# Output projection of both layers moved from split float32r products to direct fp32 matmuls, with a 64-column form for odd token tiles

A Trainium2 kernel in Tile, reviewed for correctness before it was run.

## The reference

~~~python
import math
import jax, jax.numpy as jnp
from jax import lax
import numpy as np
D_MODEL = 1024
BATCH = 1
SEQ = 1024
DEPTH = 2
GRID_W = 64
CTX_LEN = 256
HEAD_DIM = 64
A_HEADS = 8
A_KV_HEADS = 2
B_HEADS = 8
NB_KH_MAX = 8
NB_KW = 16
C_HEADS = 16
C_KV_HEADS = 2
C_WINDOW = 128
Q_BLOCK = 128
D_FF = 2816
CONV_W = 3
ROPE_THETA = 10000.0
LN_EPS = 1e-5
RMS_EPS = 1e-6
NEG = -1e30
DN_ALPHA = (2 * DEPTH) ** 0.25
DN_BETA = (8 * DEPTH) ** -0.25
N_EVEN = (DEPTH + 1) // 2
N_ODD = DEPTH // 2
A_Q = A_HEADS * HEAD_DIM
A_KV = A_KV_HEADS * HEAD_DIM
B_W = B_HEADS * HEAD_DIM
EVEN_IN = A_Q + 2 * A_KV + 3 * B_W
EVEN_MIX = A_Q + B_W
C_Q = C_HEADS * HEAD_DIM
C_KV = C_KV_HEADS * HEAD_DIM
ODD_IN = C_Q + 2 * C_KV
ODD_MIX = C_Q
kernel_name = 'hybrid_dit_gqa_natten_swa_convffn'
def layer_norm(x, g, b):
    xf = x.astype(jnp.float32)
    mu = jnp.mean(xf, -1, keepdims=True)
    var = jnp.mean(jnp.square(xf - mu), -1, keepdims=True)
    return ((xf - mu) * lax.rsqrt(var + LN_EPS) * g + b).astype(x.dtype)
def rms_norm(x, g):
    xf = x.astype(jnp.float32)
    return (xf * lax.rsqrt(jnp.mean(xf * xf, -1, keepdims=True) + RMS_EPS) * g).astype(x.dtype)
def axial_rope_tables(n_tokens):
    t = jnp.arange(n_tokens, dtype=jnp.int32)
    row = (t // GRID_W).astype(jnp.float32)
    col = (t % GRID_W).astype(jnp.float32)
    half = HEAD_DIM // 2
    inv_freq = ROPE_THETA ** (-jnp.arange(0, half, 2, dtype=jnp.float32) / half)
    ang_r = row[:, None] * inv_freq
    ang_c = col[:, None] * inv_freq
    ang = jnp.concatenate([ang_r, ang_r, ang_c, ang_c], -1)
    return jnp.cos(ang), jnp.sin(ang)
def apply_rope(x, cos, sin):
    x1, x2, x3, x4 = jnp.split(x, 4, axis=-1)
    rot = jnp.concatenate([-x2, x1, -x4, x3], -1)
    return (x * cos[None, :, None, :] + rot * sin[None, :, None, :]).astype(x.dtype)
def heads(z, n):
    return z.reshape(z.shape[0], z.shape[1], n, HEAD_DIM)
def modulate(x, shift, scale):
    return x * (1 + scale) + shift
def gqa_scores(q, k):
    return jnp.einsum('bqkgd,btkd->bkgqt', q, k).astype(jnp.float32)
def gqa_out(p, v):
    return jnp.einsum('bkgqt,btkd->bqkgd', p.astype(v.dtype), v)
def global_gqa(q_lat, k_lat, v_lat, q_ctx, k_ctx, v_ctx, ctx_out):
    B, S, H, d = q_lat.shape
    KV = k_lat.shape[2]
    G = H // KV
    scale = d ** -0.5
    k_all = jnp.concatenate([k_ctx, k_lat], 1)
    v_all = jnp.concatenate([v_ctx, v_lat], 1)
    qb = (q_lat * scale).reshape(B, S // Q_BLOCK, Q_BLOCK, KV, G, d).swapaxes(0, 1)
    def block(q):
        p = jax.nn.softmax(gqa_scores(q, k_all), axis=-1)
        return gqa_out(p, v_all)
    o = lax.map(block, qb)
    y_lat = o.swapaxes(0, 1).reshape(B, S, H * d)
    y_ctx = None
    if ctx_out:
        qc = (q_ctx * scale).reshape(B, q_ctx.shape[1], KV, G, d)
        p = jax.nn.softmax(gqa_scores(qc, k_ctx), axis=-1)
        y_ctx = gqa_out(p, v_ctx).reshape(B, q_ctx.shape[1], H * d)
    return y_lat, y_ctx
def neighbourhood_attention(q_lat, k_lat, v_lat, q_ctx, k_ctx, v_ctx, rpb, ctx_out):
    B, S, H, d = q_lat.shape
    rows = S // GRID_W
    kh = min(NB_KH_MAX, rows)
    rb = Q_BLOCK // GRID_W
    scale = d ** -0.5
    col = jnp.arange(GRID_W)
    cs = jnp.clip(col - NB_KW // 2, 0, GRID_W - NB_KW)
    kcol = cs[:, None] + jnp.arange(NB_KW)
    dcol = kcol - col[:, None]
    qb = (q_lat * scale).reshape(B, rows // rb, rb, GRID_W, H, d).swapaxes(0, 1)
    n_nb = kh * NB_KW
    def block(args):
        qblk, blk = args
        row = blk * rb + jnp.arange(rb)
        rs = jnp.clip(row - kh // 2, 0, rows - kh)
        krow = rs[:, None] + jnp.arange(kh)
        drow = krow - row[:, None]
        idx = krow[:, None, :, None] * GRID_W + kcol[None, :, None, :]
        kn = k_lat[:, idx]
        vn = v_lat[:, idx]
        bias = rpb[:, drow[:, None, :, None] + NB_KH_MAX - 1, dcol[None, :, None, :] + NB_KW - 1]
        s_nb = jnp.einsum('brwhd,brwyxhd->bhrwyx', qblk, kn).astype(jnp.float32) + bias[None]
        s_nb = s_nb.reshape(B, H, rb, GRID_W, n_nb)
        s_ctx = jnp.einsum('brwhd,bthd->bhrwt', qblk, k_ctx).astype(jnp.float32)
        p = jax.nn.softmax(jnp.concatenate([s_nb, s_ctx], -1), axis=-1)
        p_nb = p[..., :n_nb].reshape(B, H, rb, GRID_W, kh, NB_KW).astype(vn.dtype)
        p_ctx = p[..., n_nb:].astype(v_ctx.dtype)
        return (jnp.einsum('bhrwyx,brwyxhd->brwhd', p_nb, vn)
                + jnp.einsum('bhrwt,bthd->brwhd', p_ctx, v_ctx))
    o = lax.map(block, (qb, jnp.arange(rows // rb)))
    y_lat = o.swapaxes(0, 1).reshape(B, S, H * d)
    y_ctx = None
    if ctx_out:
        s = jnp.einsum('bqhd,bthd->bhqt', q_ctx * scale, k_ctx).astype(jnp.float32)
        p = jax.nn.softmax(s, axis=-1).astype(v_ctx.dtype)
        y_ctx = jnp.einsum('bhqt,bthd->bqhd', p, v_ctx).reshape(B, q_ctx.shape[1], H * d)
    return y_lat, y_ctx
def window_gqa_sink(q_lat, k_lat, v_lat, q_ctx, k_ctx, v_ctx, sink, ctx_out):
    B, S, H, d = q_lat.shape
    KV = k_lat.shape[2]
    G = H // KV
    C = k_ctx.shape[1]
    scale = d ** -0.5
    span = Q_BLOCK + 2 * C_WINDOW
    pad = ((0, 0), (C_WINDOW, C_WINDOW), (0, 0), (0, 0))
    kp = jnp.pad(k_lat, pad)
    vp = jnp.pad(v_lat, pad)
    sink5 = sink.astype(jnp.float32).reshape(1, KV, G, 1, 1)
    qb = (q_lat * scale).reshape(B, S // Q_BLOCK, Q_BLOCK, KV, G, d).swapaxes(0, 1)
    qpos = jnp.arange(Q_BLOCK)
    kpos = jnp.arange(span) - C_WINDOW
    sink_q = jnp.broadcast_to(sink5, (B, KV, G, Q_BLOCK, 1))
    def block(args):
        q, blk = args
        start = blk * Q_BLOCK
        kb = lax.dynamic_slice_in_dim(kp, start, span, axis=1)
        vb = lax.dynamic_slice_in_dim(vp, start, span, axis=1)
        abs_k = start + kpos
        valid = ((jnp.abs(kpos[None, :] - qpos[:, None]) <= C_WINDOW)
                 & ((abs_k >= 0) & (abs_k < S))[None, :])
        s_loc = jnp.where(valid, gqa_scores(q, kb), NEG)
        s_ctx = gqa_scores(q, k_ctx)
        p = jax.nn.softmax(jnp.concatenate([s_loc, s_ctx, sink_q], -1), axis=-1)
        return gqa_out(p[..., :span], vb) + gqa_out(p[..., span:span + C], v_ctx)
    o = lax.map(block, (qb, jnp.arange(S // Q_BLOCK)))
    y_lat = o.swapaxes(0, 1).reshape(B, S, H * d)
    y_ctx = None
    if ctx_out:
        qc = (q_ctx * scale).reshape(B, C, KV, G, d)
        s = jnp.concatenate([gqa_scores(qc, k_ctx), jnp.broadcast_to(sink5, (B, KV, G, C, 1))], -1)
        p = jax.nn.softmax(s, axis=-1)
        y_ctx = gqa_out(p[..., :C], v_ctx).reshape(B, C, H * d)
    return y_lat, y_ctx
def even_project(h, w_in, q_gain, k_gain):
    qa, ka, va, qb, kb, vb = jnp.split(
        h @ w_in, [A_Q, A_Q + A_KV, A_Q + 2 * A_KV, A_Q + 2 * A_KV + B_W, A_Q + 2 * A_KV + 2 * B_W], axis=-1)
    return (rms_norm(heads(qa, A_HEADS), q_gain), rms_norm(heads(ka, A_KV_HEADS), k_gain),
            heads(va, A_KV_HEADS), heads(qb, B_HEADS), heads(kb, B_HEADS), heads(vb, B_HEADS))
def even_mixer(h_lat, h_ctx, w_in, w_out, q_gain, k_gain, rpb, cos, sin, ctx_out):
    qa, ka, va, qb, kb, vb = even_project(h_lat, w_in, q_gain, k_gain)
    qa_c, ka_c, va_c, qb_c, kb_c, vb_c = even_project(h_ctx, w_in, q_gain, k_gain)
    qa = apply_rope(qa, cos, sin)
    ka = apply_rope(ka, cos, sin)
    ya, ya_c = global_gqa(qa, ka, va, qa_c, ka_c, va_c, ctx_out)
    yb, yb_c = neighbourhood_attention(qb, kb, vb, qb_c, kb_c, vb_c, rpb, ctx_out)
    y_lat = jnp.concatenate([ya, yb], -1) @ w_out
    y_ctx = (jnp.concatenate([ya_c, yb_c], -1) @ w_out) if ctx_out else None
    return y_lat, y_ctx
def odd_project(h, w_in):
    q, k, v = jnp.split(h @ w_in, [C_Q, C_Q + C_KV], axis=-1)
    return heads(q, C_HEADS), heads(k, C_KV_HEADS), heads(v, C_KV_HEADS)
def odd_mixer(h_lat, h_ctx, w_in, w_out, sink, cos, sin, ctx_out):
    q, k, v = odd_project(h_lat, w_in)
    qc, kc, vc = odd_project(h_ctx, w_in)
    q = apply_rope(q, cos, sin)
    k = apply_rope(k, cos, sin)
    y, yc = window_gqa_sink(q, k, v, qc, kc, vc, sink, ctx_out)
    return y @ w_out, ((yc @ w_out) if ctx_out else None)
def conv_ffn(h, w_up, conv_w, conv_b, w_down):
    u = h @ w_up
    L = u.shape[1]
    r = CONV_W // 2
    up = jnp.pad(u, ((0, 0), (r, r), (0, 0)))
    acc = conv_b
    for j in range(CONV_W):
        acc = acc + up[:, j:j + L] * conv_w[j]
    a, g = jnp.split(acc, 2, axis=-1)
    return (jax.nn.silu(g) * a) @ w_down
def setup_inputs(seed: int = 0) -> dict:
    key = jax.random.key(seed)
    ks = jax.random.split(key, 24)
    nrm = jax.random.normal
    f32 = jnp.float32
    return {
        'x': nrm(ks[0], (BATCH, SEQ, D_MODEL), f32),
        'c': nrm(ks[1], (BATCH, D_MODEL), f32),
        'ctx': nrm(ks[2], (BATCH, CTX_LEN, D_MODEL), f32),
        'c_ctx': nrm(ks[3], (D_MODEL,), f32),
        'ada_w': nrm(ks[4], (DEPTH, D_MODEL, 6 * D_MODEL), f32) * (0.5 * D_MODEL ** -0.5),
        'ada_b': nrm(ks[5], (DEPTH, 6 * D_MODEL), f32) * 0.02,
        'ln_g': 1.0 + 0.02 * nrm(ks[6], (DEPTH, 2, D_MODEL), f32),
        'ln_b': 0.02 * nrm(ks[7], (DEPTH, 2, D_MODEL), f32),
        'ev_w_in': nrm(ks[8], (N_EVEN, D_MODEL, EVEN_IN), f32) * D_MODEL ** -0.5,
        'ev_w_out': nrm(ks[9], (N_EVEN, EVEN_MIX, D_MODEL), f32) * (EVEN_MIX ** -0.5 * DN_BETA),
        'ev_q_gain': 1.0 + 0.02 * nrm(ks[10], (N_EVEN, HEAD_DIM), f32),
        'ev_k_gain': 1.0 + 0.02 * nrm(ks[11], (N_EVEN, HEAD_DIM), f32),
        'ev_rpb': 0.5 * nrm(ks[12], (N_EVEN, B_HEADS, 2 * NB_KH_MAX - 1, 2 * NB_KW - 1), f32),
        'od_w_in': nrm(ks[13], (N_ODD, D_MODEL, ODD_IN), f32) * D_MODEL ** -0.5,
        'od_w_out': nrm(ks[14], (N_ODD, ODD_MIX, D_MODEL), f32) * (ODD_MIX ** -0.5 * DN_BETA),
        'od_sink': nrm(ks[15], (N_ODD, C_HEADS), f32),
        'ffn_w_up': nrm(ks[16], (DEPTH, D_MODEL, 2 * D_FF), f32) * D_MODEL ** -0.5,
        'ffn_conv_w': nrm(ks[17], (DEPTH, CONV_W, 2 * D_FF), f32) * CONV_W ** -0.5,
        'ffn_conv_b': 0.02 * nrm(ks[18], (DEPTH, 2 * D_FF), f32),
        'ffn_w_down': nrm(ks[19], (DEPTH, D_FF, D_MODEL), f32) * (D_FF ** -0.5 * DN_BETA),
    }
def reference(x, c, ctx, c_ctx, ada_w, ada_b, ln_g, ln_b, ev_w_in, ev_w_out, ev_q_gain, ev_k_gain, ev_rpb,
              od_w_in, od_w_out, od_sink, ffn_w_up, ffn_conv_w, ffn_conv_b, ffn_w_down):
    S = x.shape[1]
    cos, sin = axial_rope_tables(S)
    x_lat, x_ctx = x, ctx
    for l in range(DEPTH):
        ctx_out = l < DEPTH - 1
        i = l // 2
        m_lat = [m[:, None, :] for m in jnp.split(jax.nn.silu(c) @ ada_w[l] + ada_b[l], 6, axis=-1)]
        m_ctx = jnp.split(jax.nn.silu(c_ctx) @ ada_w[l] + ada_b[l], 6, axis=-1)
        h_lat = modulate(x_lat, m_lat[0], m_lat[1])
        h_ctx = modulate(x_ctx, m_ctx[0], m_ctx[1])
        if l % 2 == 0:
            y_lat, y_ctx = even_mixer(h_lat, h_ctx, ev_w_in[i], ev_w_out[i], ev_q_gain[i], ev_k_gain[i],
                                      ev_rpb[i], cos, sin, ctx_out)
        else:
            y_lat, y_ctx = odd_mixer(h_lat, h_ctx, od_w_in[i], od_w_out[i], od_sink[i], cos, sin, ctx_out)
        x_lat = layer_norm(DN_ALPHA * x_lat + m_lat[2] * y_lat, ln_g[l, 0], ln_b[l, 0])
        f_lat = conv_ffn(modulate(x_lat, m_lat[3], m_lat[4]), ffn_w_up[l], ffn_conv_w[l], ffn_conv_b[l], ffn_w_down[l])
        x_lat = layer_norm(DN_ALPHA * x_lat + m_lat[5] * f_lat, ln_g[l, 1], ln_b[l, 1])
        if ctx_out:
            x_ctx = layer_norm(DN_ALPHA * x_ctx + m_ctx[2] * y_ctx, ln_g[l, 0], ln_b[l, 0])
            f_ctx = conv_ffn(modulate(x_ctx, m_ctx[3], m_ctx[4]), ffn_w_up[l], ffn_conv_w[l], ffn_conv_b[l], ffn_w_down[l])
            x_ctx = layer_norm(DN_ALPHA * x_ctx + m_ctx[5] * f_ctx, ln_g[l, 1], ln_b[l, 1])
    return x_lat
_drawn_inputs = setup_inputs
def setup_inputs(seed=0):
    import zlib
    import numpy as np
    out = dict(_drawn_inputs(seed))
    spreads = {}
    factors = {'ctx': 5.948,
     'ada_b': 6.028,
     'ev_q_gain': 8.0,
     'ev_k_gain': 8.0,
     'ev_rpb': 42.631,
     'od_sink': 42.365,
     'ffn_conv_b': 8.0}
    for name, (base, spread) in spreads.items():
        noise = np.random.default_rng([zlib.crc32(name.encode()), seed]).standard_normal(out[name].shape)
        drawn = base * np.exp(spread * noise) if base else spread * noise
        out[name] = __import__('jax').numpy.asarray(drawn.astype(out[name].dtype))
    for name, factor in factors.items():
        out[name] = (out[name] * factor).astype(out[name].dtype)
    return out
~~~

## The kernel before

This version passed the check below.

Parts that the change does not touch are left out, as marked.

~~~python
import math
from contextlib import ExitStack
import concourse.bass as bass
import concourse.tile as tile
from concourse import mybir
from concourse.masks import make_identity
from concourse._compat import with_exitstack
F = mybir.dt.float32
R = mybir.dt.float32r
AF = mybir.ActivationFunctionType
ALU = mybir.AluOpType
AX = mybir.AxisListType
PSUM = bass.MemoryType.PSUM
D = 1024
KT = 8
NLAT = 8
NT = 10
TLAT = 1024
TCTX = 256
TALL = 1280
HD = 64
DFF = 2816
NF = 44
ALPHA = math.sqrt(2.0)
LN_EPS = 1e-5
RMS_EPS = 1e-6
NEG = -1e30
ACTS = {
# ... lines 29 to 33 left out
ENGA = ("ADADA", "AADAD")
ORDER = [f + h for f in range(NF // 4) for h in (0, NF // 4)]
def f32(ap):
    return ap.bitcast(F)
class Kern:
# ... lines 39 to 45 left out
    def pool(self, name, bufs=1, side=None, space=None):
# ... lines 47 to 49 left out
        return self.tc.tile_pool(
            name=self.nm(name), bufs=bufs, side=side, reuse_waits="tile", **kw
        )
    def t(self, pool, shape, tag, dt=F, bufs=None):
        kw = {} if bufs is None else {"bufs": bufs}
        return pool.tile(shape, dt, tag=tag, name=self.nm(tag), **kw)
# ... lines 56 to 119 left out
    def cols_late(self, tp, ppool, rows, tag, pool=None, bufs=1, bank="small"):
# ... lines 121 to 127 left out
        def make():
            ps = self.t(ppool, [128, 512], bank)
            nc.tensor.transpose(ps[:, :n], rt[:n, :], self.ident[:n, :n])
            ct = self.t(pool or self.cst, [128, n], tag)
            nc.vector.tensor_copy(ct, ps[:, :n])
            return ct
# ... lines 134 to 140 left out
    def ada_first(self, tp, wp, pt, acc, m0):
# ... lines 142 to 154 left out
        def products(j, *qs):
            s = slice(j % 2 * 128, j % 2 * 128 + 128)
            for q in qs:
                for k in (2 * q, 2 * q + 1):
                    for c in range(4):
                        nc.tensor.matmul(
                            acc[32 * c : 32 * c + 2, s], self.cs[:, :, k],
                            wt[j, q][:, k % 2, c * 128 : (c + 1) * 128],
                            start=k == 0, stop=k == KT - 1,
                            tile_position=(0, 32 * c), skip_group_check=True,
                        )
                if q == 3:
                    ar[j] = self.t(tp, [128, 128], "ar", bufs=2)
                    nc.scalar.copy(ar[j], acc[:, s])
        def turn(j):
            ps = self.t(pt, [128, 4, 128], "tr")[:, 0]
            nc.tensor.transpose(ps, ar[j], self.ident)
            nc.vector.tensor_add(
                m0[:, :, 2 * j : 2 * j + 2],
# ... lines 174 to 178 left out
    def ada_items(self, tp, bank, jobs, W=256, nraw=1, nacc=2):
        nc, io = self.nc, self.io
        G = 1024 // W
        for l, part, vecs in jobs:
            w = io["ada_w"][l].rearrange("(k p) n -> p k n", p=128)
            for o in range(0, D, W):
# ... lines 185 to 202 left out
                for v in vecs:
                    if bank is None:
                        nc.sync.dma_start(self.d["adp"][part, :, o : o + W], acc[v])
                    else:
                        if v == vecs[0]:
                            while self.pend:
                                self.pend.pop(0)[1]()
                            br = self.t(tp, [64, W], "abr")
                            for i in range(len(vecs)):
# ... lines 212 to 247 left out
    def ada_cols(self, tp, bank, l, part):
# ... lines 249 to 264 left out
        for k in range(KT):
            n = load(k + 1) if k + 1 < KT else None
            for c in range(4):
                nc.tensor.matmul(
                    ps[32 * c : 32 * c + 2, :256], self.cs[:, :, k],
                    r[:, c * 256 : (c + 1) * 256],
                    start=(k == 0), stop=(k == KT - 1), tile_position=(0, 32 * c),
                    skip_group_check=True,
                )
            r = n
# ... lines 275 to 279 left out
    def ada_late(self, tp, bank, acc, br, l, v, part, o, W, i):
# ... lines 281 to 284 left out
        def late():
            ps = bank()
            nc.tensor.matmul(ps[:, :W], self.ones, hl[:, 0], start=True, stop=False)
            nc.tensor.matmul(ps[:, :W], self.ones, hl[:, 1], start=False, stop=True)
            nc.vector.tensor_add(br, ps[i : i + 1, :W], br)
            nc.sync.dma_start(self.d["ada"][l, v, part : part + 1, o : o + W], br)
        self.pend.append([0, late])
    def ada_sum(self, tp, bank, acc, l, v, part, o, W):
# ... lines 293 to 297 left out
        ps = bank()
        nc.tensor.matmul(ps[:, :W], self.ones, hl[:, 0], start=True, stop=False)
        nc.tensor.matmul(ps[:, :W], self.ones, hl[:, 1], start=False, stop=True)
        br = self.t(tp, [1, W], "abr", bufs=1)
        c0 = part * D + o
# ... lines 303 to 305 left out
    def mod_late(self, tp, pp, lg, lb, mods, tag, bufs=1, bank="small", eng=None):
        nc = self.nc
        eng = eng or nc.vector
        rows = [self.row128(lg), self.row128(lb)]
        for sh, sc in mods:
# ... lines 311 to 347 left out
    def build_hT(self, st, pp, xn, ab, hi, lo, bufs=2, tags=("tr", "tr"), eng=None,
                 qs=(0, 1)):
        nc = self.nc
        for q in qs:
            ps = self.t(pp, [128, 512], tags[q]).rearrange("p (j t) -> p j t", j=4)
            for j in range(4):
                k = 4 * q + j
                nc.tensor.transpose(
                    ps[:, j, :], xn[:, k * 128 : (k + 1) * 128], self.ident
                )
# ... lines 358 to 365 left out
            nc.vector.tensor_copy(h, s)
            (eng or nc.gpsimd).tensor_sub(l, s, f32(h))
    def mm3(self, ps, lh, ll, rh, rl, first, last):
        nc = self.nc
        nc.tensor.matmul(ps, lh, rh, start=first, stop=False)
        nc.tensor.matmul(ps, lh, rl, start=False, stop=False)
        nc.tensor.matmul(ps, ll, rh, start=False, stop=last)
    def prod_tok(self, pp, hT, t, ws, n, side={}):
        hi, lo, o = hT(t)
        ps = self.t(pp, [128, 512], "mm")
        for k in range(KT):
            if k in side:
                side[k]()
            self.mm3(
                ps[:, :n], hi[:, k, o : o + 128], lo[:, k, o : o + 128],
                ws[k][0][:, :n], ws[k][1][:, :n], k == 0, k == KT - 1,
            )
        return ps
    def proj_feat(self, pp, chunks, ws, evac):
        for f in range(4):
            s = slice(f * 128, (f + 1) * 128)
            for hi, lo, t0, n in chunks:
                ps = self.t(pp, [128, 512], "mm")
                for k in range(KT):
                    self.mm3(
                        ps[:, :n], ws[k][0][:, s], ws[k][1][:, s],
                        hi[:, k, :], lo[:, k, :], k == 0, k == KT - 1,
                    )
                evac(f, t0, n, ps)
    def rope(self, st, ps, nh, cos, sin, dst, ts=None, steps=(0, 1)):
        nc = self.nc
        n = nh * HD
        t1, t2 = ts or [self.t(st, [128, 512], f"rp{i}", bufs=2) for i in (1, 2)]
        cb = cos.unsqueeze(1).to_broadcast([128, nh, HD])
        if 0 in steps:
# ... lines 401 to 428 left out
    def put_T(self, st, pp, src, nh, dst, t, scale=None):
# ... lines 430 to 432 left out
        for j in range(m):
            nc.tensor.transpose(ps[:, j, :], src[:, j * 128 : (j + 1) * 128], self.ident)
        dv = dst.rearrange("j p l t -> l p j t")
        for l, v in enumerate(self.hi_lo(st, ps[:, :m], m, 128, "qst", scale)):
# ... lines 437 to 442 left out
    def l0_project(self):
# ... lines 444 to 446 left out
        H = [
# ... lines 448 to 455 left out
        def load_x(i, js=None):
            for j in js or range((4, 4, 2)[i]):
                x[i, j] = r = self.t(*((self.raw, [128, D], "raw") if i == 2 else (xp, [128, D], "x")))
                if i == 0:
# ... lines 460 to 471 left out
        def turn(i, k):
            ps = self.t(pt, [128, 4, 128], "tr")
            for j in range((4, 4, 2)[i]):
# ... lines 475 to 477 left out
                else:
                    src = x[i, j][:, k * 128 : (k + 1) * 128]
                nc.tensor.transpose(ps[:, j], src, self.ident)
            return ps
        def scaled(i, k, ps):
# ... lines 483 to 505 left out
        def split_q(j):
            r = raws.pop(j)
            for x in self.split([r[:, 0], r[:, 1]], 512):
                wq.append((x[:, 0], x[:, 1]))
# ... lines 510 to 512 left out
        def part(j, *ts):
            for t in ts:
# ... lines 515 to 517 left out
                for k in (2 * j, 2 * j + 1):
                    self.mm3(
                        psq[t], hi[:, k, o : o + 128], lo[:, k, o : o + 128],
                        *wq[k], k == 0, k == KT - 1,
# ... lines 522 to 547 left out
        def split_k(i):
            r = kraw.pop(i)
            for y in self.split([r[:, :2], r[:, 2:]], 512):
                v = y.rearrange("p a (k n) -> p a k n", n=256)
                wk.extend((v[:, 0, k], v[:, 1, k]) for k in range(2))
        E = mybir.EngineType
        engines = {E.PE, E.DVE, E.Activation, E.SP, E.Pool}
        with self.tc.manual_schedule(engines=engines), ExitStack() as e0:
# ... lines 556 to 559 left out
            def mod(j):
                turn_mod(j)
                for k in (2 * j, 2 * j + 1):
                    scaled(0, k, trs.pop(k))
            load_x(0, [0])
            load_q(0)
# ... lines 566 to 631 left out
        def bg(n):
            for x in self.pend:
                x[0] += 1
            if self.pend and self.pend[0][0] > 1:
                self.pend.pop(0)[1]()
            for _ in range(n):
                next(ada[0], None)
# ... lines 639 to 677 left out
        def done(t, ps, ev):
            if len(late) > 3:
                (late.pop(0) or int)()
            late.append(ev(t, ps))
        def tok(t, ws, n, ev, side={}):
            done(t, self.prod_tok(pp, hT, t, ws, n, side), ev)
        with self.manual_pe():
            for t in range(4):
# ... lines 686 to 717 left out
            for f in late:
                (f or int)()
        e1.close()
        self.ak = eA.enter_context(self.pool("ak", bufs=2))
# ... lines 722 to 786 left out
    def qk_pair(self, outs, q, k, qs, ks):
        for i, (x, y) in enumerate(((0, 0), (0, 1), (1, 0))):
            for a in range(2):
                r = slice(a * HD, (a + 1) * HD)
                self.nc.tensor.matmul(
                    outs[a], q[r, x, qs], k[r, y, ks], start=(i == 0), stop=(i == 2)
                )
# ... lines 794 to 817 left out
    def pipeline(self, slices, state=None, end=True):
        fifo, late, fins, size = state if state else ([], [], [], [0])
        def values(n):
            for _ in range(n):
                late.pop(0)()
        def turns(n):
            for _ in range(n):
                late.append(fifo.pop(0)())
        for loads, unit, acts, banks in slices:
            for ld in loads:
# ... lines 828 to 858 left out
    def slices(groups, hooks=()):
        out = []
        for i, (load, scores) in enumerate(groups):
            first = [g[0] for g in groups[: 3 if i == 0 else 0]]
            if i and i + 2 < len(groups):
                first = [groups[i + 2][0]]
            if i in hooks:
                first = [hooks[i]] + first
            for u in scores():
                out.append((first,) + u)
                first = []
        return out
    def pv4_banks(self, tp, pt, O, P, cols, vv, vts, dst, sp, queue):
        nc = self.nc
        m = len(cols)
        def bank(i):
            ps = self.t(pt, [128, 512], "T")
            for h in (0, 2, 1, 3):
                s = (h % 2) * 2 + h // 2
                nc.tensor.transpose(
                    ps[:, s * 128 : (s + 1) * 128],
                    P[h][:, cols[i] : cols[i] + 128], self.ident,
# ... lines 881 to 883 left out
            def late():
                for a in range(2):
                    nc.tensor.matmul(
                        O[a * HD : (a + 1) * HD], vv[:, vts[i], :],
                        pT[:, a * 256 : (a + 1) * 256], start=(i == 0), stop=(i == m - 1),
                        skip_group_check=True,
                    )
                if i == m - 1:
# ... lines 892 to 896 left out
    def pv2_banks(self, tp, pt, box, o, po, P, cols, v_of, vts, first, last, done, engs=None):
        nc = self.nc
        m = len(cols)
        def bank(i):
            n = min(2, m - i)
            ps = self.t(pt, [128, 512], "T")
            for x in range(n):
                for a in range(2):
                    s = 2 * x + a
                    nc.tensor.transpose(
                        ps[:, s * 128 : (s + 1) * 128],
                        P[a][:, cols[i + x] : cols[i + x] + 128], self.ident,
# ... lines 909 to 911 left out
            def late():
                if i == 0 and first:
                    box["O"] = self.o_half(po)
                O = box["O"][:, o : o + 128]
                for x in range(n):
                    for a in range(2):
                        s = 2 * x + a
                        nc.tensor.matmul(
                            O[a * HD : (a + 1) * HD], v_of(a, vts[i + x]),
                            pT[:, s * 128 : (s + 1) * 128],
                            start=(i + x == 0), stop=(i + x == m - 1),
                            skip_group_check=True,
                        )
                if i + 2 >= m and last:
# ... lines 926 to 930 left out
    def manual_all(self):
        E = mybir.EngineType
        return self.tc.manual_schedule(engines={E.PE, E.Activation, E.DVE})
    def attn_ab(self):
        with ExitStack() as es:
# ... lines 936 to 944 left out
            ga = self.groups_a(pools)
            sb, first, bias = self.slices_b(pools, es, eb)
            n = len(ga)
            late = []
# ... lines 949 to 957 left out
            def mod2():
                self.m2 = late[1]()
            for i, x in ((5, mods), (8, mod1), (9, mod2), (n - 6, first), (n - 4, bias)):
                ga[i] = (lambda f=ga[i][0], x=x: (x(), f()), ga[i][1])
            self.mix = (4, 10)
# ... lines 963 to 967 left out
    def groups_a(self, pools):
# ... lines 969 to 972 left out
        if True:
            kvs, qb = {}, {}
            def group(kv, t, first):
                ts = slice(t * 128, (t + 1) * 128)
                qt = slice((t % 2) * 128, (t % 2) * 128 + 128)
                def load():
                    if first:
                        kvs[kv] = (
                            self.load_k(kp, d["kA"][0, kv * HD : (kv + 1) * HD]),
# ... lines 982 to 988 left out
                def ctx_part():
                    kk = kvs[kv][0]
                    qs = qb[kv, t - t % 2]
                    P = box["P"]
# ... lines 993 to 1068 left out
    def slices_b(self, pools, es, eb):
# ... lines 1070 to 1081 left out
        def hook():
# ... lines 1083 to 1085 left out
            tables(ep)
        def first():
            nc.sync.dma_start(msk, io["maskB"])
            tables(cp)
# ... lines 1090 to 1116 left out
        def unit(j, gs, box):
            kk, qs = hd[j]["k"], hd[j]["q"]
            s = [self.t(ps, [128, 1024], "S") for _ in range(2)]
            P = self.t(Pp, [128, TALL], "P")
# ... lines 1121 to 1161 left out
        def banks(j, gs, box, engs):
# ... lines 1163 to 1165 left out
            def done():
# ... lines 1167 to 1170 left out
                )
            def of(o, P, cols, vts, first, last):
                return self.pv2_banks(
                    tp, pt, box["duo"], o, po, P, cols, lambda a, kt: v[:, kt, a], vts,
                    first, last, done, engs,
                )
            if g >= NLAT:
# ... lines 1178 to 1184 left out
                (g % 2) * 128, box["P"], [128 * i for i in range(len(vts))], vts,
                g % 2 == 0, g % 2 == 1,
            )
        def weight(k):
            r = self.t(Pp, [128, TALL], "P")
            then.extend(
                self.out_weight(io["w_out0"], k, h, r[:, h * 512 : (h + 1) * 512])
                for h in range(2)
            )
        then = []
        def rest():
            while then:
                then.pop(0)()
        out = []
        for j in range(4):
            duo = {}
            for i, gs in enumerate([[8, 9]] + [[g] for g in range(NLAT)]):
                g = gs[0]
                if g % 2 == 0:
                    duo = {}
                box = {"duo": duo}
                loads = []
                if j == 0 and i == 0:
                    loads.append(lambda: setattr(self, "mix", (4, 10)))
                if i == 4 and j < 3:
                    if j == 0:
                        loads.append(hook)
                    loads.append(lambda j=j: load_pair(j + 1))
                if i in (6, 7) and j < 3:
                    loads.append(lambda j=j, a=i - 6: bias(j + 1, a))
                loads.append(rest)
                if j == 1 and i < 5:
                    loads.append(lambda k=i: weight(k))
                if j == 3 and i == 6:
                    loads.append(lambda: then.append(self.out_y(
                        d["yT0"], NLAT, [self.t(Pp, [128, TALL], "P")[:, :1024]]
                    )))
                out.append((
                    loads, lambda j=j, gs=gs, box=box: unit(j, gs, box),
                    (lambda n, z, l: [("V", l), ("T", 5)]) if len(out) < 3
                    else (lambda n, z, l: [("V", l), ("T", n - z)]),
                    lambda j=j, gs=gs, box=box, e=None: banks(j, gs, box, e),
                ))
        return out, first, lambda: [bias(0, a) for a in range(2)]
    def split_out(self, w, r):
        self.nc.scalar.copy(w[:, 0], r)
        self.nc.vector.tensor_sub(w[:, 1], r, f32(w[:, 0]))
        return w
    def load_out(self, pool, w_out, k):
        r = self.t(pool, [128, 2, 512], "w" if pool is self.ring else "raw")
        self.nc.sync.dma_start(
            r, w_out[k * 128 : (k + 1) * 128].rearrange("p (h n) -> p h n", n=512)
        )
        return r
    def out_rows(self, w_out, k0):
        n = KT - 4
        self.wrows = {
            k: self.load_out(self.raw if k < n else self.ring, w_out, k)
            for k in list(range(n, KT)) + list(range(k0, n))
        }
    def out_weight(self, w_out, k, h, r):
        if (k, h) == (0, 0):
            self.wout = {}
        self.nc.sync.dma_start(r, w_out[k * 128 : (k + 1) * 128, h * 512 : (h + 1) * 512])
        def split(*i):
            if 0 in (i or (0,)):
                self.wout[k, h] = self.t(self.ring, [128, 2, 512], "w", R)
                self.nc.scalar.copy(self.wout[k, h][:, 0], r)
            if 1 in (i or (1,)):
                w = self.wout[k, h]
                self.nc.vector.tensor_sub(w[:, 1], r, f32(w[:, 0]))
        return split
    def out_y(self, yT, t, rs):
        nc = self.nc
        self.y0 = [
            self.t(self.ring, [128, 2, 512], "w", R).rearrange("p a (k t) -> p (a k) t", k=4)
            for _ in range(2)
        ]
        n = KT // len(rs)
        rs = [r.rearrange("p (k t) -> p k t", t=128) for r in rs]
        for i, r in enumerate(rs):
            nc.sync.dma_start(
                r, yT.rearrange("(k p) t -> p k t", p=128)[
                    :, i * n : (i + 1) * n, t * 128 : (t + 1) * 128
                ],
            )
        def split(*x):
            for i, r in enumerate(rs):
                s = slice(i * n, (i + 1) * n)
                if x in ((), (0, i)):
                    nc.scalar.copy(self.y0[0][:, s], r)
                if not x:
                    nc.gpsimd.tensor_sub(self.y0[1][:, s], r, f32(self.y0[0][:, s]))
                if x == (1, i):
                    nc.vector.tensor_sub(self.y0[1][:, s], r, f32(self.y0[0][:, s]))
        return split
    def out_project(self, w_out, yT, order, xsrc, gate_of, finish, st, wx, pp,
                    after=None, last=None, mid=None):
        nc = self.nc
        yv = yT.rearrange("(k p) t -> p k t", p=128)
        ws, first = self.wout, self.y0
        for k in range(KT):
            if (k, 0) in ws:
                continue
            if k in self.wrows:
                r = self.wrows[k]
            else:
                r = self.load_out(self.raw, w_out, k)
            for h in range(2):
                w = self.t(wx if k < KT - 1 or not self.wrows else self.ring, [128, 2, 512], "w", R)
                ws[k, h] = self.split_out(w, r[:, h])
        done = None
        ys = {}
        def load_y(t):
            ys[t] = yh, yl = [self.t(st, [128, KT, 128], n, R, bufs=2) for n in ("yh", "yl")]
            for q in range(2):
                s = slice(4 * q, 4 * q + 4)
                nc.sync.dma_start(f32(yl[:, s]), yv[:, s, t * 128 : (t + 1) * 128])
        load_y(order[1])
        gate_of(order[0])
        for t in order:
            ps = [self.t(pp, [128, 512], f"o{h}") for h in range(2)]
            x = self.t(st, [128, D], "x", bufs=3)
            nc.sync.dma_start(x, xsrc(t))
            if t == order[0]:
                yh, yl = first
            else:
                if t not in ys:
                    load_y(t)
                yh, yl = ys.pop(t)
                for q in range(2):
                    s = slice(4 * q, 4 * q + 4)
                    yr = f32(yl[:, s])
                    nc.scalar.copy(yh[:, s], yr)
                    nc.gpsimd.tensor_sub(yl[:, s], yr, f32(yh[:, s]))
            kh = [(k, h) for k in range(KT) for h in range(2)]
            if t != order[0]:
                kh.sort(key=lambda x: x[1])
            if t == order[2] and mid is not None:
                mid()
            g = gate_of(t)
            s6 = self.t(st, [128, 2, 6], "s6", bufs=3)
            for i, (k, h) in enumerate(kh):
                if i == KT and mid is not None and t == order[-1]:
                    finish(*done)
                    done = None
                self.mm3(
                    ps[h], yh[:, k], yl[:, k], ws[k, h][:, 0], ws[k, h][:, 1],
                    k == 0, k == KT - 1,
                )
                if k == KT - 1:
                    s = slice(h * 512, (h + 1) * 512)
                    tt = self.t(st, [128, 512], "hst", bufs=3)
                    nc.vector.tensor_mul(tt, ps[h], g[:, s])
                    nc.vector.scalar_tensor_tensor(
                        x[:, s], x[:, s], ALPHA, tt, ALU.mult, ALU.add
                    )
                    nc.vector.bn_stats(s6[:, h, :], x[:, s])
            self.ln(st, x, s6, t == order[-1])
            if done is not None:
                finish(*done)
            done = (t, x)
        if after is not None:
            after()
        finish(*done)
        if last is not None:
            last()
    def open_h2(self, name, n, side="right", off=0, pad=0):
        hp = self.pool(name, side=side)
        p = hp.__enter__()
        return hp, (self.at(p, (KT, n), name + "h", off, off), self.at(p, (KT, n), name + "l", 0, pad - off))
    def l0_out(self, h2l, h2c, pu):
        nc, io, d = self.nc, self.io, self.d
        with ExitStack() as es:
            wx = es.enter_context(self.pool("wx", bufs=6))
            st = es.enter_context(self.pool("o0"))
            pp = es.enter_context(self.pool("op", bufs=2, space=PSUM))
            pt = es.enter_context(self.pool("opt", bufs=2, space=PSUM))
            a = d["ada"]
            gates = {}
            self.wrows = {}
            def gate_of(t):
                v = 1 if t >= NLAT else 0
                if v not in gates:
                    gates[v] = self.t(st, [128, D], "gate")
                    self.bcast(gates[v], a[0, v, 2])
                return gates[v]
            xd = d["x1"].rearrange("(r s c) d -> s r c d", r=16, s=8, c=8)
            def xsrc(t):
                if t < NLAT:
                    return io["x"][t * 128 : (t + 1) * 128, :]
                return io["ctx"][(t - 8) * 128 : (t - 7) * 128, :]
            def finish(t, xn):
                if t < NLAT:
                    self.build_B(st, pt, xn, self.m1[0], h2l, t, d["T0"], nc.gpsimd)
# ... lines 1380 to 1386 left out
            def first_up():
                W = self.early = {}
# ... lines 1389 to 1417 left out
    def ctx_up(self, pu, ws, h):
        T = h[0].shape[2]
        ps = self.t(pu, [128, 2, T], "u")
        for v in range(2):
            for k in range(KT):
                s = slice(k % 4 * 128, k % 4 * 128 + 128)
                w = ws[2 * v + k // 4]
                self.mm3(ps[:, v], w[:, 0, s], w[:, 1, s], h[0][:, k], h[1][:, k],
                         k == 0, k == KT - 1)
        return ps
    def ffn(self, pu0, h, xsrc, gate_row, norm, W, dT, finish):
        nc, io = self.nc, self.io
        T = h[0].shape[2]
        nt = T // 128
        NP = NF // 2
        E = mybir.EngineType
# ... lines 1434 to 1439 left out
        with ExitStack() as es, self.tc.manual_schedule(engines=every):
# ... lines 1441 to 1469 left out
            for f in range(1, NP + 2):
# ... lines 1471 to 1486 left out
                if c < NP:
# ... lines 1488 to 1490 left out
                    sides(g, u[c][:, 1], c + NP)
                up = raws.pop(f + 1, None) if f < NP else None
                new = []
                if up is not None and f + 1 < NP:
# ... lines 1495 to 1516 left out
                if f >= 2:
                    i = f - 2
                    for t in range(nt):
                        s = slice(t * 128, (t + 1) * 128)
                        for n in range(2):
                            w = wd[i][n]
                            self.mm3(acc[t][:, n], gts[i][:, 0, s], gts[i][:, 1, s],
                                     w[:, 0], w[:, 1], i == 0, i == NP - 1)
            self.early = (part, self.up_parts(raws[NP + 1]))
# ... lines 1526 to 1549 left out
    def build_B(self, st, pp, xn, ab, B, t, dT, queue):
# ... lines 1551 to 1554 left out
        for q in range(2):
            ps = self.t(pp, [128, 4, 128], "tr")
            for j in range(4):
                k = 4 * q + j
                nc.tensor.transpose(
                    ps[:, j, :], xn[:, k * 128 : (k + 1) * 128], self.ident
                )
# ... lines 1562 to 1584 left out
    def build_B1(self, st, pp, xn, ab, B, t, dT):
# ... lines 1586 to 1589 left out
        for q in range(2):
            ps = self.t(pp, [128, 4, 128], "tr")
            for j in range(4):
                k = 4 * q + j
                nc.tensor.transpose(
                    ps[:, j, :], xn[:, k * 128 : (k + 1) * 128], self.ident
                )
# ... lines 1597 to 1633 left out
    def first_parts(self, l):
        def f():
            W = self.all_parts(self.up_raws(l, 0))
# ... lines 1637 to 1671 left out
    def all_parts(self, raws):
        out, call = self.up_parts(raws)
        self.some_parts(call, range(7))
        return out
    def product(self, w, r, ps, first):
        nc = self.nc
        for k in range(4):
            s = slice(k * 128, (k + 1) * 128)
            for i, (a, b) in enumerate(((0, 0), (0, 1), (1, 0))):
                nc.tensor.matmul(
                    ps, w[:, a, s], r[b][:, k], start=first and k + i == 0,
                    stop=k == 3 and i == 2, skip_group_check=True,
                )
    def load_T(self, tp, stage, dT, m, off, late=False):
# ... lines 1686 to 1709 left out
    def ffn2(self, l, B, hps, T, dT, xsrc, gate_row, view, begin, finish, norm, jobs=(),
# ... lines 1711 to 1713 left out
        NP = NF // 2
        E = mybir.EngineType
        every = {E.PE, E.Activation, E.DVE, E.Pool, E.SP}
        with ExitStack() as es:
# ... lines 1718 to 1729 left out
            def load(i):
# ... lines 1731 to 1733 left out
                if f % 2 == 0:
                    rp.append(rp.pop(0))
                    r = self.t(rp[0], [128, 2, 512], "raw")
                    nc.sync.dma_start(r, dn[:, f : f + 2, n * 512 : (n + 1) * 512])
                    wd[i], wd[i + 1] = self.split([r[:, 0], r[:, 1]], 512)
                rp.append(rp.pop(0))
                r = self.t(rp[0], [128, D], "raw")
                nc.sync.dma_start(r, d["g"][f])
                ga[i] = []
                for h in range(2):
                    ring = i < 4 or (h == 0 and i % share[0] in share[1])
                    w = self.t(self.ring if ring else gp[0], [128, 2, 512], "w", R)
                    s = r[:, h * 512 : (h + 1) * 512]
# ... lines 1747 to 1785 left out
            if pre:
                W = early[0][0]
# ... lines 1788 to 1794 left out
            def make_T(m, *which):
                if m in make:
                    make[m](*which or range(3))
            c = none()
            late_l, YQ = None, {}
            def adds(Y, Q):
                for ps in (Y, Q):
                    nc.tensor.matmul(ps, ah[:, 0, :128], ah[:, 0], start=True, stop=True)
            with self.tc.manual_schedule(engines=every):
                for m in range(4):
# ... lines 1805 to 1808 left out
                    for p in pre if m == 1 else []:
                        X, Y, Q = YQ[p] = (early["x", p],) + tuple(
# ... lines 1811 to 1815 left out
                for p in range(NP):
                    W2, call = [], lambda *x: None
                    if p == 0 and pre:
                        W2, call0 = early[1]
                        call = lambda what, i: i in (0, 2) or call0(what, i)
                    elif p == 0:
                        W2, call0 = raws
                        call = lambda what, i: (what, i) == ("s", 1) or call0(what, i)
                    elif p + 1 < NP:
                        W2, call = self.up_parts(raws)
                    if p in pre:
                        X, Y, Q = YQ[p]
                    else:
                        X = self.t(px or pu, [128, 512], f"x{p % 2}")
                        Y, Q = (self.t(pu, [128, 512], f"{x}{p % 2}") for x in "yq")
                    V = self.t(pu, [128, 512], f"v{p % 2}")
# ... lines 1832 to 1901 left out
        with ExitStack() as es, self.tc.manual_schedule(engines=every):
# ... lines 1903 to 1908 left out
            def mm(i, t, ps):
                w, x = ga[i][t // 4], wd[i]
                c = slice((t % 4) * 128, (t % 4) * 128 + 128)
                self.mm3(ps, w[:, 0, c], w[:, 1, c], x[:, 0], x[:, 1],
                         i % NP == 0, i % NP == NP - 1)
            def add(n, t, tt):
# ... lines 1915 to 1969 left out
            F = [None] * NLAT
# ... lines 1971 to 2002 left out
    def mix_down(self, tp, l):
        nc, V = self.nc, self.d["V"]
        w = self.io["down"][l].rearrange("(f p) n -> p f n", p=128)
        HF = NF // 4
# ... lines 2007 to 2029 left out
    def ffn7(self, l, B, hps, T, dT, xsrc, gate_row, view, begin, finish, norm,
# ... lines 2031 to 2033 left out
        NP = NF // 2
        HF = NF // 4
        E = mybir.EngineType
        every = {E.PE, E.Activation, E.DVE, E.Pool, E.SP}
        with ExitStack() as es:
# ... lines 2039 to 2066 left out
            def raw():
                rp.append(rp.pop(0))
                return self.t(rp[0], [128, 2, 512], "raw")
            def load(j):
# ... lines 2071 to 2150 left out
            if pre:
                W = early[0][0]
# ... lines 2153 to 2159 left out
            def make_T(m, *which):
                if m in make:
                    make[m](*which or range(3))
            c = none()
            late_l, YQ = None, {}
# ... lines 2165 to 2167 left out
            def adds(*banks):
                for ps in banks:
                    nc.tensor.matmul(ps, ah[:, 0, :128], ah[:, 0], start=True, stop=True)
            with self.tc.manual_schedule(engines=every):
                for m in range(4):
# ... lines 2173 to 2176 left out
                for p in pre:
                    Q = self.t(pu, [128, 512], f"q{p}")
# ... lines 2179 to 2182 left out
                for p in range(NP):
                    W2, call = [], lambda *x: None
                    if p == 0 and pre:
                        W2, call0 = early[1]
                        call = lambda what, i: i in (0, 2) or call0(what, i)
                    elif p + 1 < NP:
                        W2, call = self.up_parts(raws)
                    if p in pre:
                        X, Y, Q = YQ[p]
                    else:
                        X = self.t(px or pu, [128, 512], f"x{p % 2}")
                        Y = self.t(px or pu, [128, 512], f"y{p % 2}")
                        Q = self.t(pu, [128, 512], f"q{p % 2}")
                    V = self.t(pu, [128, 512], f"v{p % 2}")
# ... lines 2197 to 2212 left out
                    c.a1()
                    def first():
                        self.product(W[1], T[0], V, True)
                        nc.scalar.copy(u1, cols(V))
                    def second():
                        self.product(W[4], T[1], Y, False)
                        nc.scalar.copy(Q, Y)
                    two = (second, first) if p in pre else (first, second)
                    two[0]()
                    if p + 2 < NP:
# ... lines 2223 to 2273 left out
        with ExitStack() as es, self.tc.manual_schedule(engines=every):
# ... lines 2275 to 2287 left out
            X, Y = ([self.t(pd, [128, 512], f"d{x}{t}") for t in range(4)] for x in "xy")
            banks = (Y, X, X, Y, Y, X, Y)
            NS = 7 * HF
            last = 9
            def mm(i, t):
                q, f = divmod(i, HF)
                c = slice(t * 128, t * 128 + 128)
                for k, (a, b) in enumerate(((0, 0), (0, 1), (1, 0))):
                    nc.tensor.matmul(
                        banks[q][t], ga[i][:, a, c], wd[i][:, b],
                        start=q < 2 and f + k == 0, stop=f == HF - 1 and k == 2,
                        skip_group_check=True,
                    )
            def gated(t):
# ... lines 2302 to 2347 left out
            for i in range(NS - last):
# ... lines 2349 to 2353 left out
                for t in range(4):
                    mm(i, t)
                for f in jobs.pop(i, ()):
                    f()
            assert not jobs and 2 * ahead > NS
# ... lines 2359 to 2368 left out
    def l1_project(self, H, abc, wkv, kv):
        nc, io, d = self.nc, self.io, self.d
        with ExitStack() as es:
# ... lines 2372 to 2408 left out
            def ev_q(h0):
                def ev(t, ps):
# ... lines 2411 to 2417 left out
                    if h0:
                        for u in (0, 1) if t == 0 else (t + 1,):
                            load_rows(u + 1)
                            if u < NLAT:
                                self.scale_rows(*xs.pop(u), gb["ln_g"], gb["ln_b"])
                    if h0 and t == NLAT - 1:
                        return q
# ... lines 2425 to 2430 left out
            def sum_rows(i):
# ... lines 2432 to 2437 left out
                ):
                    yield
            def products(t, ws, n, evac, turn=()):
                hi, lo, o = hT(t)
                ps = self.t(pp, [128, 512], "mm")
# ... lines 2443 to 2472 left out
            E = mybir.EngineType
# ... lines 2474 to 2527 left out
    def attn_c(self):
        nc, d, io = self.nc, self.d, self.io
        self.mix = (4, 10)
        with self.eC as es:
# ... lines 2532 to 2607 left out
            O = self.t(po, [128, 512], "pv")
            def group(kv, t, b):
# ... lines 2610 to 2620 left out
                def scores():
                    qt = slice((t % 2) * 128, (t % 2) * 128 + 128)
                    P = box["P"] = []
# ... lines 2624 to 2683 left out
    def l1_out(self, h2l, px):
        nc, io, d = self.nc, self.io, self.d
        with ExitStack() as es:
# ... lines 2687 to 2699 left out
            E = self.early = {}
# ... lines 2701 to 2705 left out
            def first_x():
                for p in range(2):
                    X, Y = (self.t(px, [128, 512], f"{x}{p}") for x in "xy")
# ... lines 2709 to 2903 left out
_INS = [
# ... lines 2905 to 2961 left out
def kernel(**inputs):
# ... lines 2963 to 2970 left out
    for name, shape in _INS:
# ... lines 2972 to 2974 left out
        io[name] = nc.dram_tensor(
            f"in_{name}_dram", a.shape, _mybir.dt.from_np(a.dtype), kind="ExternalInput"
        ).ap()
    io["out"] = nc.dram_tensor("out_0_dram", (1024, 1024), F, kind="ExternalOutput").ap()
# ... lines 2979 to 2983 left out
~~~

## The change

The attention output projection used to split both operands into a high and a low float32r part and issue three matmuls per product. This version keeps weights and activations as plain fp32 and issues fp32 matmuls directly, so the low parts, their subtractions and the second `y0` tile disappear. Activations of every token tile after the first go by DMA straight into one `y` tile. Even token tiles use the full 128 stationary columns, and odd ones use two 64-column halves of the same bank.

~~~diff
--- before.py
+++ after.py
@@ -1226,10 +1226,9 @@
                     lambda j=j, gs=gs, box=box, e=None: banks(j, gs, box, e),
                 ))
         return out, first, lambda: [bias(0, a) for a in range(2)]
     def split_out(self, w, r):
-        self.nc.scalar.copy(w[:, 0], r)
-        self.nc.vector.tensor_sub(w[:, 1], r, f32(w[:, 0]))
+        self.nc.scalar.copy(f32(w[:, 0]), r)
         return w
     def load_out(self, pool, w_out, k):
         r = self.t(pool, [128, 2, 512], "w" if pool is self.ring else "raw")
         self.nc.sync.dma_start(
@@ -1248,18 +1247,14 @@
         self.nc.sync.dma_start(r, w_out[k * 128 : (k + 1) * 128, h * 512 : (h + 1) * 512])
         def split(*i):
             if 0 in (i or (0,)):
                 self.wout[k, h] = self.t(self.ring, [128, 2, 512], "w", R)
-                self.nc.scalar.copy(self.wout[k, h][:, 0], r)
-            if 1 in (i or (1,)):
-                w = self.wout[k, h]
-                self.nc.vector.tensor_sub(w[:, 1], r, f32(w[:, 0]))
+                self.nc.scalar.copy(f32(self.wout[k, h][:, 0]), r)
         return split
     def out_y(self, yT, t, rs):
         nc = self.nc
         self.y0 = [
             self.t(self.ring, [128, 2, 512], "w", R).rearrange("p a (k t) -> p (a k) t", k=4)
-            for _ in range(2)
         ]
         n = KT // len(rs)
         rs = [r.rearrange("p (k t) -> p k t", t=128) for r in rs]
         for i, r in enumerate(rs):
@@ -1271,13 +1266,9 @@
         def split(*x):
             for i, r in enumerate(rs):
                 s = slice(i * n, (i + 1) * n)
                 if x in ((), (0, i)):
-                    nc.scalar.copy(self.y0[0][:, s], r)
-                if not x:
-                    nc.gpsimd.tensor_sub(self.y0[1][:, s], r, f32(self.y0[0][:, s]))
-                if x == (1, i):
-                    nc.vector.tensor_sub(self.y0[1][:, s], r, f32(self.y0[0][:, s]))
+                    nc.scalar.copy(f32(self.y0[0][:, s]), r)
         return split
     def out_project(self, w_out, yT, order, xsrc, gate_of, finish, st, wx, pp,
                     after=None, last=None, mid=None):
         nc = self.nc
@@ -1295,29 +1286,24 @@
                 ws[k, h] = self.split_out(w, r[:, h])
         done = None
         ys = {}
         def load_y(t):
-            ys[t] = yh, yl = [self.t(st, [128, KT, 128], n, R, bufs=2) for n in ("yh", "yl")]
+            ys[t] = y = self.t(st, [128, KT, 128], "y", bufs=2)
             for q in range(2):
                 s = slice(4 * q, 4 * q + 4)
-                nc.sync.dma_start(f32(yl[:, s]), yv[:, s, t * 128 : (t + 1) * 128])
+                nc.sync.dma_start(y[:, s], yv[:, s, t * 128 : (t + 1) * 128])
         load_y(order[1])
         gate_of(order[0])
         for t in order:
             ps = [self.t(pp, [128, 512], f"o{h}") for h in range(2)]
             x = self.t(st, [128, D], "x", bufs=3)
             nc.sync.dma_start(x, xsrc(t))
             if t == order[0]:
-                yh, yl = first
+                y = f32(first[0])
             else:
                 if t not in ys:
                     load_y(t)
-                yh, yl = ys.pop(t)
-                for q in range(2):
-                    s = slice(4 * q, 4 * q + 4)
-                    yr = f32(yl[:, s])
-                    nc.scalar.copy(yh[:, s], yr)
-                    nc.gpsimd.tensor_sub(yl[:, s], yr, f32(yh[:, s]))
+                y = ys.pop(t)
             kh = [(k, h) for k in range(KT) for h in range(2)]
             if t != order[0]:
                 kh.sort(key=lambda x: x[1])
             if t == order[2] and mid is not None:
@@ -1327,12 +1313,14 @@
             for i, (k, h) in enumerate(kh):
                 if i == KT and mid is not None and t == order[-1]:
                     finish(*done)
                     done = None
-                self.mm3(
-                    ps[h], yh[:, k], yl[:, k], ws[k, h][:, 0], ws[k, h][:, 1],
-                    k == 0, k == KT - 1,
-                )
+                n = 128 if t % 2 == 0 else 64
+                for c in range(0, 128, n):
+                    nc.tensor.matmul(
+                        ps[h][c : c + n], y[:, k, c : c + n], f32(ws[k, h][:, 0]),
+                        start=k == 0, stop=k == KT - 1, skip_group_check=n < 128,
+                    )
                 if k == KT - 1:
                     s = slice(h * 512, (h + 1) * 512)
                     tt = self.t(st, [128, 512], "hst", bufs=3)
                     nc.vector.tensor_mul(tt, ps[h], g[:, s])
~~~

## The check

The check is the build for the chip, then a run in the instruction-level simulator with its race detector on. The run must end, and the outputs must be finite and agree with the reference within bounds. The ways it can end:

A. it passes
B. a data race: two accesses to the same memory (SBUF, PSUM or DRAM) that nothing orders, a PSUM bank conflict among them
C. a semaphore race: a wait that different increments can meet, or an increment or clear that is not ordered with a wait and can change what the wait sees
D. deadlock or hang: instructions wait on each other for ever, whether the build finds the cycle, the simulator stops, or the run times out
E. NaN or inf turns up in an output or on the way
F. wrong values: finite, but they differ from the reference by more than the check allows
G. a read of memory that was never written or still holds another tile's data, or an access out of bounds
H. the build refuses the kernel: no space, an operand or instruction that the hardware rules do not allow, or a check of the builder such as low-precision accumulation
I. the chip stops the program with an error

## The review, before the run

**PSUM accumulation (most doubtful).**
- For odd `t`, each `(k, h)` issues two matmuls into `ps[h][c : c + n]` with `c` = 0 and 64, and both carry `start=k == 0`.
- Two groups are therefore open in one 2 KiB bank. They cover partitions 0–63 and 64–127, which are quadrants 0–1 and 2–3.
- The Trainium skill's PSUM page says a first matmul clears written-bits only over the bank × the quadrants it writes. The second start therefore leaves the first half's bits set, and k = 1..7 accumulate in both halves.
- The passing version already interleaves this way. `ada_cols` opens four column groups inside its `k` loop, and `pv4_banks` writes `O[a * HD : (a + 1) * HD]` with `start=(i == 0)` for both halves.
- `stop` falls at k = 7 for each half. `skip_group_check=n < 128` covers only the split case.

**Tile position.** No `tile_position` is given. The `pv` matmuls also omit it with 64 output rows at partition 64, so it is inferred from the output start. K is 128, so the row position is 0.

**Operand legality.**
- Both operands are F: `y` is an F tile or `f32(first[0])`, and the weight is `f32(ws[k, h][:, 0])`.
- The moving width is 512, one full bank and the stated maximum for all dtypes.
- The ada matmuls appear to be unsplit fp32 on column tiles already.

**Unwritten halves.**
- `w[:, 1]` is now never written. The only visible reader was `mm3` in `out_project`, and that call is gone.
- `split_out`, `out_weight` and `out_y` all write `[:, 0]` or `y0[0]`. `self.wout` and `self.y0` have no other visible consumer.
- The remaining risk is a hidden caller of `split_out` that still feeds `mm3`. The feed-forward code that is visible uses `self.split` and `up_parts`.

**`y0` shape and calls.**
- The single tile `[128, 2, 512]`, rearranged, is `[128, 8, 128]`. `y[:, k, c : c + n]` is then in range for k 0..7.
- `split()` and `split(0, i)` copy; `split(1, i)` becomes a no-op. In `out_weight`, `split(1)` is likewise a no-op. Hidden callers that pass these arguments lose nothing that is still read.

**Weight coverage.** In layer 0, `weight(k)` fills k = 0..4 for both `h`, and `out_project` fills k = 5..7. That is six tiles in `wx` with `bufs=6`. Every one holds the full fp32 row, with no rounded high part left behind.

**Buffers and order.**
- The tag `y` has two slots of 4 KiB, against four such slots for `yh` and `yl`, so space shrinks by 8 KiB per partition.
- `load_y(order[1])` takes one slot and `order[2]` the other. From `order[3]` on, the DMA waits for the matmuls of two trips earlier, as the old `yl` did.
- Tile orders DMA write → PE read → slot release. The bitcast accesses keep the same tile, and `f32(yl[:, s])` was already a DMA destination.
- The ring holds one tile fewer (11 instead of 12 for `wout` plus `y0` in layer 0), so slot pressure falls and no new wait cycle appears.

**PSUM readers.** `nc.vector.tensor_mul(tt, ps[h], g[:, s])` is issued after both halves at k = 7 and reads the whole tile, so it depends on both. In layer 0 the `o0`/`o1` tags keep two slots each. No explicit semaphores are involved.

**Numerics.** One fp32 product replaces three float32r terms that dropped low × low, so accuracy should not fall. Rows `c..c+n` of the output match token columns `c..c+n` of `y`, so no row is lost or swapped.

**Names.** `n`, `c` and `y` in the loop shadow nothing used later. A collision of tag `y` with another tile in `st` is possible only in hidden code.

Least trust: the odd-tile pair of 64-column groups, then hidden users of `split_out`.

Chances: A 87%, B 1%, C 1%, D 2%, E 1%, F 3%, G 2%, H 3%, I 0%.

Forecast: A

## The result

The version passed the check. It also gave the right result on a Trainium2 chip.

## Which parts matter

Each of these was run through the same check:

- the change without its part at lines 1230 to 1231 (from `self.nc.scalar.copy(w[:, 0], r)`) of the kernel before: passed the check

## Why

**What decides.** The version passed the build, the simulator with its race detector and the comparison with the reference. It also gave the right result on a Trainium2 chip. The places below are where it could have broken.

**Two open groups in one bank.**
- For odd `t` the loop `for c in range(0, 128, n)` runs with n = 64. Each `(k, h)` writes `ps[h][0:64]` and then `ps[h][64:128]`, both with `start=k == 0`.
- The second start comes while the first half's sum is still open in the same bank.
- The Trainium skill's PSUM page says a first matmul clears written-bits over the bank and only the 32-partition quadrants it writes. The halves are quadrants 0–1 and 2–3, so neither start touches the other's bits, and k = 1..7 add in both.
- With n = 16 this separation would be lost. Two pieces would share a quadrant and its written-bits, and an output that starts at partition 16 is not at one of the column tile positions 0, 32, 64 and 96 (not run).
- Setting `start` only for c = 0 would leave the upper half to whatever bits the bank's earlier use left (not run).

**Both operands are whole fp32.**
- The matmul reads `y[:, k, c : c + n]` and `f32(ws[k, h][:, 0])`. One fp32 product replaces the three terms of `mm3`.
- `out_weight`, `out_y` and `split_out` now copy through `f32(...)`, so the tile keeps the fp32 value and not the float32r high part.
- The run with the part at lines 1230 to 1231 left out bears on this. There `split_out` still copies into the float32r view and subtracts a low part into `w[:, 1]`. The new matmul reads only `w[:, 0]`, so the low part of those rows is dropped.
- In layer 0 those are rows k = 5..7, since `weight(k)` supplies k = 0..4. That run passed too. If the float32r copy rounds, as the subtraction after it implies, the check does not depend on `split_out` being exact, and its pass says little about how much accuracy was kept there.

**The unwritten halves.** `w[:, 1]` in the weight tiles is no longer written, and the second `y0` tile no longer exists. The visible reader of both was the `mm3` call in `out_project`, which is gone. The simulator fills unwritten memory with NaN and refuses most reads of bytes that still belong to an earlier tile, so a remaining reader of `w[:, 1]` that reached an output would have shown.

**Slots and order.**
- The tag `y` has `bufs=2`. `load_y(order[1])` takes one slot and `order[2]` the other. The load for `order[3]` needs the slot of `order[1]`, whose matmuls were issued two trips earlier. The waiter stands after the holder in code order, so no cycle forms.
- For each token tile after the first, Tile orders the DMA into `y` before the matmuls that read it.
- The ring holds 10 weight tiles and 1 activation tile in layer 0 where it held 10 and 2. In `wx`, k = 5..7 for two `h` take 6 tiles against `bufs=6`, as before.

**The reader of the bank.** `nc.vector.tensor_mul(tt, ps[h], g[:, s])` follows both halves of k = 7 and reads the whole bank. It depends on both matmuls, so it cannot see a half sum.

**Not settled.** No run varied n, the start flags or the other two copies. The numerical margin was not printed, and neither was any timing. The run with the part left out was shown only against the check.

## On a chip

A simulator pass alone leaves open whether its written-bits model matches silicon when two groups start in one bank; the Trainium skill's PSUM page gives a measured per-quadrant rule for trn2 that covers halves at partitions 0 and 64. For this version the run on the Trainium2 chip closes that question. No chip run was shown for the variant with a part left out.

## The review in hindsight

The forecast was right. The step that decided it was the quadrant count: "They cover partitions 0–63 and 64–127, which are quadrants 0–1 and 2–3." From this it concluded that the second start spares the first half's bits, and it found the same interleaving in `ada_cols` and `pv4_banks`, which already passed. Tracing every reader of the low half closed the other large risk as far as the code is visible.

One point was worth more attention. The review noted "no rounded high part left behind" as a property of the weights, without asking whether the check could tell. The run that kept the old `split_out` passed, so for those rows it could not.

## What to carry to other kernels

When a matmul is cut into column pieces that accumulate in one PSUM bank, check that each piece with its own start flag owns whole 32-partition quadrants. When a split-precision product becomes a single one, trace every reader of the dropped low part and every copy that still rounds. A pass may not show such a rounding: here the variant that kept the float32r copy in `split_out` passed as well.
